# A change to a kernel

A Trainium2 kernel in raw Bass. Each change is traced through the code before it is run; then its result is given, and at the end why.

## The inputs

From the reference program:

~~~python
D_MODEL = 1024
BATCH = 1
SEQ = 512
DEPTH = 1
DEC_BATCH = 8
DEC_SEQ = 4
PAST_LEN = 2048
PAGE_SIZE = 128
D_MIX = D_MODEL
D_HGRN = D_MIX // 2
H_HGRN = 4
DK_HGRN = D_HGRN // H_HGRN
DV_HGRN = D_HGRN // H_HGRN
D_FOX = D_MIX - D_HGRN
H_FOX = 8
DH_FOX = D_FOX // H_FOX
D_FF = 2816
CHUNK_HGRN = 64
Q_BLOCK = 128
EPS = 1e-6
TINY = 1e-30
NEG = -1e30
D_IN = 4 * D_HGRN + 3 * D_FOX + H_FOX
kernel_name = 'hymba_hgrn2_fox_macaron_step'
_drawn_inputs = setup_inputs
def setup_inputs(seed: int = 0) -> dict:
    key = jax.random.key(seed)
    ks = jax.random.split(key, 24)
    n_pages = PAST_LEN // PAGE_SIZE
    n_used = DEC_BATCH * n_pages
    n_pool = n_used + max(1, n_used // 4)
    nrm = jax.random.normal
    f32 = jnp.float32
    page_table = jax.random.permutation(ks[0], n_pool)[:n_used].reshape(DEC_BATCH, n_pages).astype(jnp.int32)
    return {
        'x_prompt': nrm(ks[1], (BATCH, SEQ, D_MODEL), f32),
        'x_sample': nrm(ks[2], (DEC_BATCH, DEC_SEQ, D_MODEL), f32),
        'cache_k': nrm(ks[3], (DEPTH, n_pool, PAGE_SIZE, H_FOX, DH_FOX), f32),
        'cache_v': nrm(ks[4], (DEPTH, n_pool, PAGE_SIZE, H_FOX, DH_FOX), f32),
        'cache_logf': jax.nn.log_sigmoid(3.0 + nrm(ks[5], (DEPTH, n_pool, PAGE_SIZE, H_FOX), f32)),
        'state_hgrn': 0.5 * nrm(ks[6], (DEPTH, DEC_BATCH, H_HGRN, DK_HGRN, DV_HGRN), f32),
        'page_table': page_table,
        'norm_ffn1': 1.0 + 0.02 * nrm(ks[7], (DEPTH, D_MODEL), f32),
        'ffn1_w_in': nrm(ks[8], (DEPTH, D_MODEL, 2 * D_FF), f32) * D_MODEL ** -0.5,
        'ffn1_w_out': nrm(ks[9], (DEPTH, D_FF, D_MODEL), f32) * D_FF ** -0.5,
        'norm_mix': 1.0 + 0.02 * nrm(ks[10], (DEPTH, D_MODEL), f32),
        'w_in_mix': nrm(ks[11], (DEPTH, D_MODEL, D_IN), f32) * D_MODEL ** -0.5,
        'hgrn_lb': nrm(ks[12], (DEPTH, D_HGRN), f32),
        'fox_f_bias': 3.0 + 0.5 * nrm(ks[13], (DEPTH, H_FOX), f32),
        'hgrn_out_gain': 1.0 + 0.02 * nrm(ks[14], (DEPTH, D_HGRN), f32),
        'fox_out_gain': 1.0 + 0.02 * nrm(ks[15], (DEPTH, D_FOX), f32),
        'w_out_mix': nrm(ks[16], (DEPTH, D_MIX, D_MODEL), f32) * D_MIX ** -0.5,
        'norm_ffn2': 1.0 + 0.02 * nrm(ks[17], (DEPTH, D_MODEL), f32),
        'ffn2_w_in': nrm(ks[18], (DEPTH, D_MODEL, 2 * D_FF), f32) * D_MODEL ** -0.5,
        'ffn2_w_out': nrm(ks[19], (DEPTH, D_FF, D_MODEL), f32) * D_FF ** -0.5,
        'norm_final': 1.0 + 0.02 * nrm(ks[20], (D_MODEL,), f32),
    }
def setup_inputs(seed=0):
    import zlib
    import numpy as np
    out = dict(_drawn_inputs(seed))
    spreads = {}
    factors = {'norm_ffn1': 4.959,
     'hgrn_out_gain': 8.0,
     'fox_out_gain': 5.144,
     'norm_ffn2': 8.0,
     'norm_final': 2.963}
    for name, (base, spread) in spreads.items():
        noise = np.random.default_rng([zlib.crc32(name.encode()), seed]).standard_normal(out[name].shape)
        drawn = base * np.exp(spread * noise) if base else spread * noise
        out[name] = __import__('jax').numpy.asarray(drawn.astype(out[name].dtype))
    for name, factor in factors.items():
        out[name] = (out[name] * factor).astype(out[name].dtype)
    return out
~~~

## The kernel

This version passes the check below. Parts that the changes do not touch are left out, as marked.

~~~python
from contextlib import ExitStack
import numpy as np
import concourse.bass as bass
from concourse import mybir
F32 = mybir.dt.float32
F32R = mybir.dt.float32r
I32 = mybir.dt.int32
U8 = mybir.dt.uint8
ACT = mybir.ActivationFunctionType
ALU = mybir.AluOpType
AX_X = mybir.AxisListType.X
ds = bass.ds
P = 128
# ... lines 14 to 17 left out
SEQ = 512
DB, DS_ = 8, 4
NS = DB * DS_
T = SEQ + NS
# ... lines 22 to 26 left out
CHUNKS = (12, 10)
H_HG, H_FX, DH = 4, 8, 64
# ... lines 29 to 31 left out
PAGES, PAGE, N_POOL = 16, 128, 160
PAST = PAGES * PAGE
UC = 2 * P
# ... lines 35 to 37 left out
def build(nc, io):
    y_prompt, y_sample, k_prompt, v_prompt, lf_prompt, s_prompt, k_sample, v_sample, lf_sample, s_sample = io["outs"]
    ctx = ExitStack()
    with ctx:
        ROW = 4 * T
        X0 = (nc.sbuf_base + 63) // 64 * 64
        Z0 = X0 + KD * ROW
        T0 = Z0 + 2 * KD * ROW + 2 * CHUNKS[0] * ROW
# ... lines 46 to 48 left out
        def at(name, shape, dt, offset):
            size = int(np.prod(shape[1:])) * (1 if dt == U8 else 4)
            assert offset + size <= END, (name, offset + size, END)
            return nc.alloc_sbuf_tensor_at(name, shape, dt, offset=offset)
# ... lines 53 to 81 left out
        SQ_AT = top[0]
# ... lines 83 to 87 left out
        ident = const("ident", [P, P])
# ... lines 89 to 93 left out
        ffT = const("forgetT", [H_FX, T])
        ps = ctx.enter_context(nc.psum_tensor("ps", [P, 8, 512], F32))
        def sem(name):
            return ctx.enter_context(nc.semaphore(name))
# ... lines 98 to 140 left out
        N_TOK = [P] * TT + [NS]
# ... lines 142 to 149 left out
        T_Q, T_F, T_I, T_G, T_FQ, T_FK, T_FV = (4 * n for n in range(7))
# ... lines 151 to 153 left out
        NJ = D_FX // P
# ... lines 155 to 165 left out
        page_row = const("page_row", [1, P], I32)
# ... lines 167 to 173 stand in the diff
        mix_consts = sem("mix_consts")
        iota_done, mask_step = sem("iota_done"), sem("mask_step")
        lb_step = sem("lb_step")
        def mix_tile(base, i, parts=slice(0, P), cols=slice(0, T)):
            return pT[parts, ds(i + base, 1), cols].rearrange("p o t -> p (o t)")
        def nat(dst_prompt, dst_sample, i):
            if i < TT:
                return dst_prompt[0, 0, i * P:(i + 1) * P].rearrange("t h d -> t (h d)")
            return dst_sample[0].rearrange("b t h d -> (b t) (h d)")
# ... lines 183 to 211 left out
        def make_mix_consts(pool):
# ... lines 213 to 247 left out
            nc.gpsimd.affine_select(d_later[:, :].rearrange("p (b g) -> p b g", g=PAGES), d_later[:, :].rearrange(
                "p (b g) -> p b g", g=PAGES), pattern=[[PAGES, DB], [0, PAGES]], compare_op=ALU.is_ge, fill=0.0,
                base=PAGES - 1, channel_multiplier=-1).then_inc(const_done, 1)
            pool.wait_ge(const_done, 18)
            pool.sem_inc(mix_consts, 1)
        class Steps:
            def __init__(self, name, steps):
                self.sem, self.steps = sem(name), steps.split()
# ... lines 256 to 268 stand in the diff
        def unit_at(u):
# ... lines 270 to 281 stand in the diff
            return x + 1 + min(x + 1, KEYS_BY_SCALAR), max(0, x + 1 - KEYS_BY_SCALAR)
        M_AT = [RING + n * 4 * SLOT for n in range(6)]
        G_AT = [a + 4 * KD * UC for a in M_AT]
        class Area:
            def __init__(self, start, size):
                self.top, self.end = start, start + size
            def take(self, name, shape, dt=F32):
                t = at(name, shape, dt, self.top)
                self.top += (int(np.prod(shape[1:])) * 4 + 31) // 32 * 32
                assert self.top <= self.end, (name, self.top - self.end)
                return t
# ... lines 293 to 299 stand in the diff
        d_p = area.take("d_prob", [P, 4 * PAGE])
# ... lines 301 to 312 stand in the diff
        h_Q = [area.take(f"h_q{n}", [P, SEQ]) for n in range(2)]
        h_T = area.take("h_totals", [P, SEQ])
        h_v = area.take("h_values", [P, TT, P])
        h_sc = [area.take(f"h_scores{n}", [P, SEQ]) for n in range(2)]
        h_ss, h_ms, h_r, h_t = (area.take(f"h_norm_{n}", [P, TT]) for n in ("sum", "mean", "root", "step"))
# ... lines 318 to 320 left out
        area = Area(row(8), 4 * ROW)
        s_S0 = area.take("s_states", [P, H_HG, DB // 2, P])
        s_o = area.take("s_out", [P, P])
        area = Area(row(12), 4 * ROW)
# ... lines 325 to 332 left out
        s_T2, s_T4 = const("s_totals2", [P, H_HG * NS // 2]), const("s_totals4", [P, H_HG * NS // 4])
# ... lines 334 to 343 stand in the diff
        prob = [area.take(f"prob{j}", [P, SEQ]) for j in range(2)]
        probT = [area.take(f"probT{j}", [P, SEQ]) for j in range(2)]
        fx_max, fx_nmax, fx_sum = (area.take(f"fx_{n}", [P, 2, TT]) for n in ("max", "neg_max", "sum"))
        fx_inv = area.take("fx_inv", [P, TT])
# ... lines 348 to 360 left out
        d_row = const("d_same_row", [P, NR])
# ... lines 362 to 364 left out
        d_w = [at(f"d_weights{n}", [P, NR], F32, SQ_AT + 12 * P + 4 * NR * n) for n in range(2)]
        d_cqx = at("d_cum_pick", [P, DB, DS_], F32, SQ_AT + 12 * P + 8 * NR)
        assert 12 * P + 8 * NR + 4 * NS <= 4 * T
        d_causal = const("d_causal", [NR, DS_])
        d_mx = const("d_max", [P, 4])
        d_sm = const("d_shift", [P, 4])
# ... lines 371 to 377 stand in the diff
        h_pe = Steps("hg_pe", "vt kt state out yt")
# ... lines 379 to 389 left out
        k_stored = [sem("k_stored0"), sem("k_stored1")]
# ... lines 391 to 397 stand in the diff
        hh_hi, hh_lo = sem("hg_out_hi"), sem("hg_out_lo")
# ... lines 399 to 402 left out
        dk_landed = [sem(f"dk_landed{n}") for n in range(K_RING)]
        dv_landed = [sem(f"dv_landed{n}") for n in range(V_RING)]
        sfx_landed = [sem(f"sfx_landed{n}") for n in range(2)]
        d_zero, dq_done = sem("d_zero"), sem("dq_done")
        kT_done, kc_act, kc_dve, qk_done, sb_done, new_done = (sem(n) for n in (
            "kT_done", "kc_act", "kc_dve", "qk_done", "sb_done", "new_done"))
        sn_done, snm_done, mx_step, mxT_done, top_step, topB_done, dd_step, de_done = (sem(n) for n in (
            "sn_done", "snm_done", "mx_step", "mxT_done", "top_step", "topB_done", "dd_step", "de_done"))
        dexp = [sem("dexp_a"), sem("dexp_b")]
        ls_step, lsB_done, w_step = sem("ls_step"), sem("lsB_done"), sem("w_step")
        pt_done, pt_copied = [sem("pt_done_a"), sem("pt_done_b")], [sem("pt_copied_a"), sem("pt_copied_b")]
        pv_done, oc_done = sem("pv_done"), [sem("oc_a"), sem("oc_b")]
        oT_done, oF_done = sem("oT_done"), sem("oF_done")
# ... lines 416 to 440 left out
        def suffix_store(sp):
            sp.wait_ge(suf_ready, 1)
            for r in range(8):
                page, quad = 2 * (r // 4) + r % 2, r % 4 // 2
                sp.dma_start(suf_d[:, quad, :, page, :], d_inc[r:P:8, :, :]).then_inc(suf_stored, 16)
        def gates_vector(dve):
# ... lines 447 to 450 left out
            for i in range(H_HG):
# ... lines 452 to 468 stand in the diff
        def states_in(sp, hb):
            for h in range(H_HG):
                sp.dma_start(s_S0[:, h, :, :], io["state_hgrn"][0, hb * 4:hb * 4 + 4, h].rearrange("b k v -> k b v"))\
                    .then_inc(S0_landed, 16)
        def states_out(sp, hb, h):
# ... lines 474 to 495 stand in the diff
            for b in range(2):
                suffix_load(sp, b)
            for x in range(TURNS):
# ... lines 499 to 522 stand in the diff
                for hb in range(2):
# ... lines 524 to 529 left out
                if x == 10:
                    sp.wait_ge(s_act.sem, s_act.after("vn"))
                    sp.dma_start(nat(v_prompt, v_sample, TT), d_vn[0:NS, :]).then_inc(v_stored, 16)
# ... lines 533 to 535 left out
                        sp.dma_start(s_prompt[0, 0, h], h_S[:, TT - 1, :]).then_inc(S_stored, 16)
# ... lines 537 to 549 stand in the diff
            sp.wait_ge(k_stored[1], 16 * 2)
            sp.wait_ge(v_stored, 16 * (TT + 1))
            sp.wait_ge(lf_stored, 32)
# ... lines 553 to 629 left out
        def states_tensor(pe, x):
# ... lines 631 to 702 left out
            if 0 <= c < 2 * TT + 1:
# ... lines 704 to 707 left out
                src, i = (T_FK, c) if c < TT + 1 else (T_FV, c - TT - 1)
# ... lines 709 to 712 left out
        def fox_scores_tensor(pe, x):
            for u in range(UNITS):
                if x != unit_at(u):
                    continue
                h, r = divmod(u, 3)
                j = h % 2
# ... lines 719 to 725 stand in the diff
                    pe.wait_ge(hp_done, 8 * H_HG)
                c0 = 0
                for t in UNIT_TILES[r]:
                    pe.matmul(ps[:, B_L, c0:c0 + (t + 1) * P], q_aug[j][:, t * P:(t + 1) * P], k_aug[j][:, 0:(t + 1) * P],
                              start=True, stop=True, skip_group_check=True).then_inc(fs_done, 1)
                    c0 += (t + 1) * P
        def fox_tensor(pe, x):
# ... lines 733 to 739 stand in the diff
                        if u >= 12:
                            pe.wait_ge(fn_lo, u // 6 - 1)
                    else:
                        pe.wait_ge(kv_copied, 2 * TT + 1)
# ... lines 744 to 750 stand in the diff
                            pe.wait_ge(fo_scaled, 2 * h)
# ... lines 752 to 761 left out
            for j in range(NJ):
                if x == NORM_AT[j] + 6 - 2 * (j == NJ - 1):
                    pe.wait_ge(fn_v, 6 * j + 6)
                    pe.wait_ge(fpt_copied, min(UNITS, 6 * j + 12))
                    if j == NJ - 1:
                        pe.wait_ge(fn_lo, j)
# ... lines 768 to 774 stand in the diff
                return
            if x % 2 == 0:
                pe.wait_ge(dk_landed[n % K_RING], 64 * (n // K_RING + 1))
# ... lines 778 to 788 left out
        def rows_tensor(pe, x):
# ... lines 790 to 799 left out
            if x == 4 or (i == 1 and 1 <= b < DB):
                pe.wait_ge(dq_done, 2 * b + 2)
                if b == 0:
                    pe.wait_ge(dc_step, 13)
                    pe.wait_ge(lf_copied, 1)
                else:
                    pe.wait_ge(pt_copied[0], 2 * b)
                if b >= 3:
                    pe.wait_ge(oF_done, 2 * (b - 2))
                for j in range(NJ):
                    mm = pe.matmul(ps[0:NR, B_M, M_NEW:M_NEW + NS], d_q[b % 2][:, j * NR:(j + 1) * NR],
                                   pT[:, T_FK + j, SEQ:T], start=(j == 0), stop=(j == NJ - 1), skip_group_check=True)
                mm.then_inc(new_done, 1)
            if i == 2 and 1 <= b <= DB:
                pe.wait_ge(dexp[1], b)
                if b < DB:
                    pe.wait_ge(sn_done, b + 1)
                else:
                    pe.wait_ge(oF_done, 2 * (b - 2))
                for p in range(4):
                    mm = pe.transpose(ps[:, B_M, M_PT + p * 2 * NR:M_PT + (p + 1) * 2 * NR],
                                      d_p[2 * NR:P, p * PAGE:(p + 1) * PAGE], ident[2 * NR:P, 2 * NR:P])
                mm.then_inc(pt_done[1], 1)
            if i == 3 and 1 <= b <= DB:
                pe.wait_ge(mx_step, 8 * b)
                pe.wait_ge(pt_copied[1], b)
                pe.transpose(ps[0:1, B_M, M_MAX:M_MAX + P], d_mx[:, 2:3], ident[:, :]).then_inc(mxT_done, 1)
            if i == 4 and 1 <= b <= DB:
                pe.wait_ge(top_step, 2 * b)
                pe.matmul(ps[:, B_M, M_TOP:M_TOP + 1], d_top[:, :], ones[0:1, 0:1], start=True, stop=True,
                          skip_group_check=True).then_inc(topB_done, 1)
            if i == 5 and 1 <= b <= DB:
                pe.wait_ge(ls_step, 2 * b)
                pe.matmul(ps[:, B_M, M_SUM:M_SUM + 1], d_rows[:, :], d_ls[:, 3:4], start=True, stop=True,
                          skip_group_check=True).then_inc(lsB_done, 1)
            if i == 6 and b < DB:
                pe.wait_ge(dexp[0], 2 * b + 2)
                if b:
                    pe.wait_ge(w_step, 2 * b)
                for p in range(4):
                    pe.transpose(ps[:, B_M, M_PT + p * 2 * NR:M_PT + (p + 1) * 2 * NR],
                                 d_p[0:2 * NR, p * PAGE:(p + 1) * PAGE], ident[0:2 * NR, 0:2 * NR])
                pe.transpose(ps[0:NS, B_M, M_PTN:M_PTN + NR], d_pn[:, :], ident[0:NR, 0:NR]).then_inc(pt_done[0], 1)
            for c in range(DB):
                if x == OUT_AT[c]:
                    pe.wait_ge(oc_done[0], c + 1)
                    pe.wait_ge(oc_done[1], c + 1)
                    pe.wait_ge(w_step, 2 * c + 2)
                    if c < 6:
                        pe.wait_ge(pt_copied[0], 2 * b + 2)
                    elif c == 6:
                        pe.wait_ge(w_step, 2 * DB)
# ... lines 852 to 861 stand in the diff
                b, s = divmod(n, SETS)
                half, pp = divmod(s, 2)
                for q in range(2):
                    g = 2 * half + q
                    mm = pe.matmul(ps[g * NR:(g + 1) * NR, B_S, pp * 2 * PAGE:(pp + 1) * 2 * PAGE],
                                   d_q[b % 2][:, j * NR:(j + 1) * NR], d_kT[:, y % 2, k, q * 2 * PAGE:(q + 1) * 2 * PAGE],
# ... lines 868 to 874 stand in the diff
                        pe.wait_ge(oc_done[half], b)
# ... lines 876 to 886 stand in the diff
# ... lines 887 to 899 left out
            if active:
                scores(y, 1)
                b, i = divmod(y, 8)
                if i % 4 == 3:
# ... lines 904 to 908 left out
                    rows = slice(half * 2 * NR, (half + 1) * 2 * NR)
                    pe.matmul(ps[rows, B_S, :], d_bias[0:NR, rows], d_sfx[b % 2][0:NR, :], start=False, stop=True,
                              skip_group_check=True).then_inc(sb_done, 1)
        def mix_tensor(pe):
# ... lines 913 to 919 stand in the diff
                    pe.wait_ge(d_zero, 4)
                    pe.wait_ge(f_ready, 2 * H_HG)
                products_tensor(pe, x)
# ... lines 923 to 928 stand in the diff
            pe.wait_ge(fn_lo, NJ + 1)
# ... lines 930 to 960 left out
        def states_scalar(act, x):
# ... lines 962 to 981 left out
            if x == 27:
                act.wait_ge(s_dve.sem, s_dve.after("r4"))
                go(s_y[:, :], s_o[:, :], ACT.Copy, scale=s_r[:, 0:1])
            c = x - KV_AT - 1
# ... lines 986 to 994 stand in the diff
                    dst = v_nat[:, c - TT - 1, :]
                n = N_TOK[c % (TT + 1)] if c < TT + 1 else P
                nc.scalar.activation(dst, ps[0:n, B_D, :], ACT.Copy).then_inc(kv_copied, 1)
        def fox_stage_scalar(act, x):
            for h in range(H_FX):
                if x == (FOX_AT - 2 if h < 2 else unit_at(3 * (h - 2) + 2) + 1):
                    j = h % 2
                    if h < 2:
                        act.wait_ge(aug_const, 8)
                    else:
                        act.wait_ge(fs_done, 4 * (h - 1))
                    nc.scalar.activation(q_aug[j][0:DH, :], pT[j * DH:(j + 1) * DH, T_FQ + h // 2, 0:SEQ], ACT.Copy,
# ... lines 1007 to 1013 stand in the diff
                        act.wait_ge(fpv_done, u - 1)
                    nc.scalar.activation(probT[u % 2][:, 0:n], ps[:, B_D, 0:n], ACT.Copy).then_inc(fpt_copied, 1)
            for j in range(NJ):
                if x == NORM_AT[j] + 7 - 2 * (j == NJ - 1):
                    act.wait_ge(fn_T, j + 1)
                    nc.scalar.activation(o_hi[:, H_HG + j, 0:SEQ], ps[:, B_D, :], ACT.Copy, scale=fx_gain[:, j:j + 1])\
# ... lines 1020 to 1026 stand in the diff
                        act.wait_ge(fpt_done, u - 1)
# ... lines 1028 to 1048 left out
        def decode_scalar(act, x):
# ... lines 1050 to 1059 left out
            def copy_key(k):
                act.wait_ge(kT_done, 2 * x + k + 1)
                if x >= 2:
                    act.wait_ge(qk_done, 2 * (x - 1))
                nc.scalar.activation(d_kT[:, x % 2, k, :], ps[:, B_KT + k, :], ACT.Copy).then_inc(kc_act, 1)
            def probabilities(b, half):
# ... lines 1066 to 1069 left out
                rows = slice(half * 2 * NR, (half + 1) * 2 * NR)
                nc.scalar.activation(d_p[rows, :], ps[rows, B_S, :], ACT.Exp, bias=d_sm[rows, 1:2],
                                     accum_out=d_ls[rows, 0:1]).then_inc(dexp[half], 1)
                if half == 0:
                    nc.scalar.activation(d_pn[:, :], d_pn[:, :], ACT.Exp, bias=d_sm[0:NR, 1:2],
                                         accum_out=d_ls[0:NR, 1:2]).then_inc(dexp[0], 1)
            def copy_probsT(b, half):
# ... lines 1077 to 1079 left out
                nc.scalar.activation(d_pT[b % 2][:, half, :, :].rearrange("s p r -> s (p r)"),
                                     ps[:, B_M, M_PT:M_PT + 8 * NR], ACT.Copy).then_inc(pt_copied[half], 1)
                if half == 0:
                    nc.scalar.activation(d_pTn[b % 2][0:NS, :], ps[0:NS, B_M, M_PTN:M_PTN + NR], ACT.Copy)\
# ... lines 1084 to 1096 stand in the diff
                probabilities(b - 1, 1)
            for c in range(DB):
# ... lines 1099 to 1108 stand in the diff
                copy_probsT(b - 1, 1)
            if i == 3 and b + 1 < DB:
                query(b + 1)
# ... lines 1112 to 1118 stand in the diff
                nc.scalar.activation(fx_t[:, :], fx_t[:, :], ACT.Exp).then_inc(fx_step, 1)
                act.wait_ge(fx_step, 4)
                nc.scalar.activation(fx_t[:, :], fx_t[:, :], ACT.Ln, bias=1.0).then_inc(fx_step, 1)
# ... lines 1122 to 1148 left out
        def forget_vector(dve, x):
            if x == 0:
                dve.wait_ge(ff_ready, 1)
                nc.vector.tensor_scalar(fx_z[:, :], ffT[:, :], f_bias[:, 0:1], None, ALU.add).then_inc(fx_step, 1)
                dve.wait_ge(fx_step, 1)
                nc.vector.tensor_scalar(fx_t[:, :], fx_z[:, :], -1.0, None, ALU.mult).then_inc(fx_step, 1)
                dve.wait_ge(fx_step, 2)
                nc.vector.tensor_tensor(fx_t[:, :], fx_t[:, :], fx_z[:, :], ALU.min).then_inc(fx_step, 1)
            if x == 1:
                dve.wait_ge(fx_step, 5)
                nc.vector.scalar_tensor_tensor(fx_lf[:, :], fx_z[:, :], 0.0, fx_t[:, :], ALU.min,
                                               ALU.subtract).then_inc(fx_step, 1)
                dve.wait_ge(fx_step, 6)
# ... lines 1162 to 1169 stand in the diff
                                      ident[0:H_FX, 0:H_FX].rearrange("k (o h) -> k o h", o=1)
                                      .to_broadcast([H_FX, P // H_FX, H_FX])).then_inc(dc_step, 1)
                nc.vector.tensor_reduce(d_selx[:, :], ident[:, :].rearrange("p (a h) -> p a h", h=H_FX), AX_X, ALU.add)\
# ... lines 1173 to 1353 left out
        def fox_stage_vector(dve, x):
            for h in range(H_FX):
                if x == (FOX_AT - 2 if h < 2 else unit_at(3 * (h - 2) + 2) + 1):
                    j = h % 2
                    if h < 2:
                        dve.wait_ge(aug_const, 8)
                    else:
                        dve.wait_ge(fs_done, 4 * (h - 1))
                    nc.vector.tensor_copy(k_aug[j][0:DH, :], pT[j * DH:(j + 1) * DH, T_FK + h // 2, 0:SEQ])\
# ... lines 1363 to 1369 stand in the diff
                    dve.wait_ge(fpv_done, 3 * h + 3)
                    nc.vector.tensor_tensor(o_nat[:, :, h * DH:(h + 1) * DH],
                                            ps[:, B_C, 0:TT * DH].rearrange("p (t d) -> p t d", d=DH),
# ... lines 1373 to 1379 stand in the diff
                        c1 = c0 + (t + 1) * P
                        dve.wait_ge(fs_done, TT * h + UNIT_TILES[r][-1] + 1)
# ... lines 1382 to 1424 left out
        def decode_vector(dve, x):
# ... lines 1426 to 1459 left out
            if i == 3 and 1 <= b <= DB:
# ... lines 1461 to 1464 left out
                nc.vector.tensor_copy(d_top[:, NR:P].rearrange("o (g r) -> o g r", r=NR),
                                      d_top[:, 0:NR].rearrange("o (g r) -> o g r", g=1).to_broadcast([1, 3, NR]))\
                    .then_inc(top_step, 1)
# ... lines 1468 to 1471 left out
            if i == 5 and 1 <= b <= DB:
                dve.wait_ge(lsB_done, b)
                nc.vector.reciprocal(d_ls[:, 4:5], ps[:, B_M, M_SUM:M_SUM + 1]).then_inc(w_step, 1)
# ... lines 1475 to 1482 stand in the diff
                    for p in range(2):
                        half = slice(p * DH, (p + 1) * DH)
                        src = ps[half, B_M, M_OUT:M_OUT + P].rearrange("d (j t a q) -> d j t a q", j=NJ, t=DS_, q=2)
                        for j in range(NJ):
                            op = nc.vector.tensor_copy(oF[half, T_FV + j, SEQ + c * DS_:SEQ + (c + 1) * DS_],
                                                       src[:, j, :, j, p])
                        op.then_inc(oF_done, 1)
# ... lines 1490 to 1610 left out
        def mix_gpsimd(pool):
            pool.wait_ge(ff_done, 1)
            nc.gpsimd.memset(d_vn[:, :], 0.0).then_inc(dvn_zero, 1)
            for x in range(TURNS):
                levels_gpsimd(pool, x)
                states_gpsimd(pool, x)
                if x == FOX_AT - 5:
                    pool.wait_ge(h_pe.sem, h_pe.after("vt", H_HG - 1))
                    for j in range(2):
                        nc.gpsimd.memset(q_aug[j][:, :], 0.0).then_inc(aug_const, 1)
# ... lines 1621 to 1628 stand in the diff
                src = io["x_prompt"][0, i * P:(i + 1) * P, :] if i < TT else io["x_sample"].rearrange("b t d -> (b t) d")
                sp.dma_start(x_nat[0:N_TOK[i], i, :], src).then_inc(x_landed[i], 16)
            sp.dma_start(gains[:, 0, :], io["norm_ffn1"][0].rearrange("(k p) -> p k", p=P),
# ... lines 1632 to 2072 left out
_OUTS = [(1, SEQ, D), (DB, DS_, D), (1, 1, SEQ, H_FX, DH), (1, 1, SEQ, H_FX, DH), (1, 1, SEQ, H_FX),
         (1, 1, H_HG, P, P), (1, DB, DS_, H_FX, DH), (1, DB, DS_, H_FX, DH), (1, DB, DS_, H_FX), (1, DB, H_HG, P, P)]
def kernel(**inputs):
# ... lines 2076 to 2078 left out
    arrays, io = {}, {}
# ... lines 2080 to 2082 left out
        io[name] = nc.dram_tensor(f"in_{name}", a.shape, mybir.dt.from_np(a.dtype), kind="ExternalInput").ap()
    io["outs"] = [nc.dram_tensor(f"out_{i}", s, F32, kind="ExternalOutput").ap() for i, s in enumerate(_OUTS)]
# ... lines 2085 to 2087 left out
~~~

## The check

Each version is built for the chip and then run in the instruction-level simulator with its race detector on. The run must end, and the outputs must be finite and agree with the reference within bounds. A version can fail by a data race, a semaphore race, a deadlock, NaN or inf, wrong values, a read of memory that it has not written, or a refusal by the build. The simulator fills memory that was never written with NaN and refuses most reads of bytes that still belong to an earlier tile. The race detector takes semaphore waits and drains, with what follows from them, as order. Queue order serves between TensorE's matmuls and transposes, except in the row-tile case below; on another engine it does not order a compute instruction's write after an earlier compute instruction's read, whatever the distance. It also counts as data races, when nothing orders them, two engines on one PSUM bank and 32-partition quadrant, reads included; two matmuls from different row tiles of one tiling mode into one bank and quadrant; and two Pool instructions in which different Q7 cores both read or both write the same 16 partitions, the cores being counted from each operand's start partition. A wait on an engine's compute instruction covers its earlier compute instructions. Most reads of SBUF or PSUM bytes last written under another tensor's name are refused, padding included.

## Change 1, to the kernel above

~~~diff
--- before.py
+++ after.py
@@ -167,7 +167,6 @@
         settled = const("settled", [P, NL + 4])
         bmask = const("bmask", [NS, DB])
         bmask4 = const("bmask_heads", [P, DB])
-        cum_d = nc.dram_tensor("cum_scratch", (2, H_FX, SEQ), F32, kind="Internal").ap()
         suf_d = nc.dram_tensor("suffix_scratch", (DB * 2, 2, H_FX, 4, PAGE), F32, kind="Internal").ap()
         gates_done = sem("gates_done")
         const_done = sem("const_done")
@@ -256,13 +255,14 @@
             def after(self, step, turn=0):
                 return turn * len(self.steps) + (self.steps.index(step) + 1)
         SETS, SET_PAGES = 4, 4
-        K_RING, V_RING = 3, 6
+        K_RING, V_RING = 3, 7
         HEAD_AT = [2 + 8 * i for i in range(H_HG)]
-        FOX_AT = 38
+        FOX_AT = 37
         UNIT_TILES = ((0, 1), (2,), (3,))
         UNITS = H_FX * len(UNIT_TILES)
         TURNS = 76
         KEYS_BY_SCALAR = 36
+        AUG_Q, AUG_K, AUG = slice(64, 64 + H_FX), slice(96, 96 + H_FX), 96 + H_FX
         B_KT, B_S, B_O, B_M, B_L, B_C, B_D = 0, 2, 3, 4, 5, 6, 7
         M_NEW, M_CUM, M_LF, M_PT, M_PTN, M_MAX, M_TOP, M_SUM, M_OUT = 0, 0, 64, 0, 256, 0, 0, 0, 0
         NR = DS_ * H_FX
@@ -270,12 +270,23 @@
             return FOX_AT + u + u // 6
         def value_turn(b, half, k):
             if b == DB - 1:
-                return 8 * b + (10 if half == 0 else 14) + k
-            return 8 * b + (13 if half == 0 else 17) + k
+                return 8 * b + (9 if half == 0 else 11) + k // 2
+            return 8 * b + (9 if half == 0 else 13) + k
         VALUE_PAIRS = sorted(((b, half, k) for b in range(DB) for half in range(2) for k in range(4)),
                              key=lambda v: (value_turn(*v), v))
         def values_of(x):
             return [(w, v) for w, v in enumerate(VALUE_PAIRS) if value_turn(*v) == x]
+        LATE_SET = 29
+        LATE_PAIRS = [VALUE_PAIRS.index((DB - 1, 0, k)) for k in range(2)]
+        RING_PAIRS = [w for w in range(len(VALUE_PAIRS)) if w not in LATE_PAIRS]
+        FREED_BY = dict(zip(RING_PAIRS, RING_PAIRS[V_RING:]))
+        def value_slot(w):
+            if w in LATE_PAIRS:
+                n = LATE_SET % K_RING
+                half = 2 * LATE_PAIRS.index(w)
+                return d_k[n][:, half:half + 2, :], dk_landed[n], 64 * (LATE_SET // K_RING + 2)
+            r = RING_PAIRS.index(w)
+            return d_v[r % V_RING], dv_landed[r % V_RING], 32 * (r // V_RING + 1)
         def values_through(b, half):
             return 2 * VALUE_PAIRS.index((b, half, 3)) + 2
         def keys_copied(x):
@@ -293,7 +304,7 @@
         def row(n):
             return Z0 + n * ROW
         d_k = [at(f"d_keys{n}", [P, SET_PAGES, D_FX], F32, M_AT[n]) for n in range(K_RING)]
-        d_v = [at(f"d_values{n}", [P, 2, D_FX], F32, G_AT[n]) for n in range(V_RING)]
+        d_v = [at(f"d_values{n}", [P, 2, D_FX], F32, (G_AT + [T0 + 4 * D_FX])[n]) for n in range(V_RING)]
         d_kT = at("d_keysT", [P, 2, 2, SET_PAGES * PAGE], F32, M_AT[3])
         area = Area(M_AT[4], 4 * KD * UC)
         d_sfx = [area.take(f"d_suffix{n}", [P, 4 * PAGE]) for n in range(2)]
@@ -301,12 +312,12 @@
         tmp = area.take("mix_tmp", [P, SEQ])
         area = Area(M_AT[5], 4 * KD * UC)
         d_pT = [area.take(f"d_probT{n}", [P, 2, 4, 2 * NR]) for n in range(2)]
-        d_o = area.take("d_out", [P, D_FX])
+        d_o = [area.take("d_out0", [P, D_FX]), at("d_out1", [P, D_FX], F32, T0)]
         d_q = [area.take(f"d_queries{n}", [P, NJ * (NR + 2)]) for n in range(2)]
         d_pn = area.take("d_prob_new", [NR, NS])
         d_pTn = [area.take(f"d_probT_new{n}", [P, NR]) for n in range(2)]
-        fx_z, fx_t, fx_lf, fx_cum, fx_ncum = (at(f"forget_{n}", [H_FX, T], F32, G_AT[i]) for i, n in enumerate(
-            ("z", "t", "log", "cum", "neg_cum")))
+        fx_z, fx_t, fx_lf = (at(f"forget_{n}", [H_FX, T], F32, G_AT[i]) for i, n in enumerate(("z", "t", "log")))
+        fx_cum = ffT
         lf_nat = at("lf_nat", [P, TT + 1, H_FX], F32, G_AT[5])
         area = Area(row(0), 8 * ROW)
         h_K = [area.take(f"h_k{n}", [P, SEQ]) for n in range(2)]
@@ -334,10 +345,10 @@
         s_sc = const("s_scores", [NS, H_HG * NS])
         s_ss, s_ms, s_r, s_t = (const(f"s_norm_{n}", [P, 1]) for n in ("sum", "mean", "root", "step"))
         v_nat = at("v_nat", [P, TT, D_FX], F32, row(8))
-        k_st = [at(f"k_staged{n}", [P, D_FX], F32, row(12) + n * 4 * D_FX) for n in range(2)]
+        k_st = [at(f"k_staged{n}", [P, D_FX], F32, row(12) + n * 4 * D_FX) for n in range(4)]
         area = Area(row(2 * KD + T_I), 4 * ROW)
-        q_aug = [area.take(f"q_aug{j}", [97, SEQ]) for j in range(2)]
-        k_aug = [area.take(f"k_aug{j}", [97, SEQ]) for j in range(2)]
+        q_aug = [area.take(f"q_aug{j}", [AUG, SEQ]) for j in range(2)]
+        k_aug = [area.take(f"k_aug{j}", [AUG, SEQ]) for j in range(2)]
         area = Area(row(2 * KD + T_F), 4 * ROW)
         o_nat = area.take("o_nat", [P, TT, D_FX])
         area = Area(row(2 * KD + T_Q), 4 * ROW)
@@ -371,7 +382,6 @@
         d_ls = const("d_sums", [P, 8])
         fx_step = sem("fx_step")
         lft_done, lf_copied, lf_stored = sem("lft_done"), sem("lf_copied"), sem("lf_stored")
-        cum_stored = sem("cum_stored")
         hk_ready, hq_upd, hk_upd, hT_upd, hl_done, hp_done = (sem(f"hg_{n}") for n in (
             "k_ready", "q_updated", "k_updated", "totals", "level_done", "picked"))
         sc_zero = sem("sc_zero")
@@ -391,7 +401,7 @@
         v_stored = sem("v_stored")
         aug_const = sem("aug_const")
         q_staged, k_staged = sem("q_staged"), sem("k_staged_s")
-        cum_landed = [sem("cum_landed0"), sem("cum_landed1")]
+        head_rows = sem("head_rows")
         fs_done, fs_masked, fs_max, fs_exp = (sem(n) for n in ("fs_done", "fs_masked", "fs_max", "fs_exp"))
         fpt_done, fpt_copied, fpv_done, fo_scaled = (sem(n) for n in ("fpt_done", "fpt_copied", "fpv_done", "fo_scaled"))
         fn_sq, fn_v, fn_a, fn_T, fn_hi, fn_lo = (sem(n) for n in ("fn_sq", "fn_v", "fn_a", "fn_T", "fn_hi", "fn_lo"))
@@ -452,17 +462,20 @@
                 f = mix_tile(T_F, i)
                 dve.wait_ge(f_ready, i + 1)
                 nc.vector.tensor_scalar(f, f, TINY, None, ALU.max).then_inc(f_ready, 1)
-        def page_loads(sp, index, cache, dst, landed):
-            _, pages = nc.values_load_multi_w_load_instructions(
-                page_row[0:1, index], engines=(mybir.EngineType.SP,), min_val=0, max_val=N_POOL - 1)
-            for m, page in enumerate(pages):
-                sp.dma_start(dst[:, m, :], cache[0, ds(page, 1)].rearrange("o s h d -> (o s) (h d)")).then_inc(landed, 16)
-        def key_set(sp, n):
-            page_loads(sp, ds(n * SET_PAGES, SET_PAGES), io["cache_k"], d_k[n % K_RING], dk_landed[n % K_RING])
-        def value_pair(sp, w):
+        def page_load(sp, page, cache, dst, landed):
+            sp.dma_start(dst, cache[0, ds(page, 1)].rearrange("o s h d -> (o s) (h d)")).then_inc(landed, 16)
+        def key_set(sp, n, pages):
+            b, s = divmod(n, SETS)
+            if s == 0:
+                _, pages[b] = nc.values_load_multi_w_load_instructions(
+                    page_row[0:1, ds(b * PAGES, PAGES)], engines=(mybir.EngineType.SP,), min_val=0, max_val=N_POOL - 1)
+            for m in range(SET_PAGES):
+                page_load(sp, pages[b][s * SET_PAGES + m], io["cache_k"], d_k[n % K_RING][:, m, :], dk_landed[n % K_RING])
+        def value_pair(sp, w, pages):
             b, half, k = VALUE_PAIRS[w]
-            page_loads(sp, ds(b * PAGES + 8 * half + 4 * (k // 2) + k % 2, 2, 2), io["cache_v"], d_v[w % V_RING],
-                       dv_landed[w % V_RING])
+            dst, landed, _ = value_slot(w)
+            for q in range(2):
+                page_load(sp, pages[b][8 * half + 4 * (k // 2) + 2 * q + k % 2], io["cache_v"], dst[:, q, :], landed)
         def suffix_load(sp, b):
             sp.dma_start(d_sfx[b % 2][0:NR, :], suf_d[2 * b:2 * b + 2].rearrange("a q h p s -> (a q h) (p s)"))\
                 .then_inc(sfx_landed[b % 2], 16)
@@ -474,22 +487,13 @@
             sp.wait_ge(s_dve.sem, s_dve.after(f"S{hb}{h}"))
             sp.dma_start(s_sample[0, hb * 4:hb * 4 + 4, h].rearrange("b k v -> k b v"), s_S0[:, h, :, :])\
                 .then_inc(Sn_stored, 16)
-        def cum_rows(sp, h):
-            j = h % 2
-            if h < 2:
-                sp.wait_ge(aug_const, 4)
-            else:
-                sp.wait_ge(fs_done, 4 * (h - 1))
-            sp.dma_start(q_aug[j][64:65, :], cum_d[0, h:h + 1, :]).then_inc(cum_landed[j], 16)
-            sp.dma_start(k_aug[j][96:97, :], cum_d[1, h:h + 1, :]).then_inc(cum_landed[j], 16)
-        def mix_early_sync(sp):
+        def mix_sync(sp):
+            pages = {}
             sp.wait_ge(w_lo_ready, 2 * P_MIX_OUT)
             for n in range(2):
-                key_set(sp, n)
+                key_set(sp, n, pages)
             sp.wait_ge(mm_done, 2 * P_MIX_OUT - 1)
-            key_set(sp, 2)
-        def mix_sync(sp):
-            mix_early_sync(sp)
+            key_set(sp, 2, pages)
             sp.wait_ge(ff_done, 1)
             states_in(sp, 0)
             sp.wait_ge(suf_stored, 16 * 8)
@@ -499,24 +503,24 @@
                 b, i = divmod(x, 8)
                 if x % 2 and x // 2 + K_RING < DB * SETS:
                     sp.wait_ge(kT_done, 2 * x + 2)
-                    key_set(sp, x // 2 + K_RING)
-                if x == 3:
-                    sp.wait_ge(fx_step, 8)
-                    sp.dma_start(cum_d[0], fx_cum[:, 0:SEQ]).then_inc(cum_stored, 16)
-                    sp.dma_start(cum_d[1], fx_ncum[:, 0:SEQ]).then_inc(cum_stored, 16)
+                    key_set(sp, x // 2 + K_RING, pages)
+                if x == 4:
                     sp.wait_ge(lf_copied, 1)
                     sp.dma_start(lf_prompt[0, 0].rearrange("(i p) h -> p i h", p=P), lf_nat[:, 0:TT, :],
                                  allow_slow_non_contiguous=True).then_inc(lf_stored, 16)
                     sp.dma_start(lf_sample[0].rearrange("b t h -> (b t) h"), lf_nat[0:NS, TT, :]).then_inc(lf_stored, 16)
-                if x == 5:
-                    sp.wait_ge(cum_stored, 32)
-                    sp.wait_ge(lf_stored, 32)
-                if 5 <= x < 5 + V_RING:
-                    value_pair(sp, x - 5)
+                if 4 <= x < 4 + V_RING:
+                    if x == 4 + 5:
+                        sp.wait_ge(lf_stored, 32)
+                    value_pair(sp, x - 4, pages)
                 for w, _ in values_of(x):
-                    if w + V_RING < len(VALUE_PAIRS):
+                    if w in FREED_BY:
                         sp.wait_ge(pv_done, 2 * w + 2)
-                        value_pair(sp, w + V_RING)
+                        value_pair(sp, FREED_BY[w], pages)
+                if x == 60:
+                    sp.wait_ge(kT_done, 4 * (LATE_SET + 1))
+                    for w in LATE_PAIRS:
+                        value_pair(sp, w, pages)
                 if i == 1 and 2 <= b + 1 < DB:
                     sp.wait_ge(sb_done, 2 * b)
                     suffix_load(sp, b + 1)
@@ -537,13 +541,10 @@
                 c = x - KV_AT - 2
                 if 0 <= c < TT + 1:
                     sp.wait_ge(kv_copied, c + 1)
-                    sp.dma_start(nat(k_prompt, k_sample, c), k_st[c % 2][0:N_TOK[c], :]).then_inc(k_stored[c % 2], 16)
+                    sp.dma_start(nat(k_prompt, k_sample, c), k_st[c % 4][0:N_TOK[c], :]).then_inc(k_stored[c % 2], 16)
                 elif TT + 1 <= c < 2 * TT + 1:
                     sp.wait_ge(kv_copied, c + 1)
                     sp.dma_start(nat(v_prompt, v_sample, c - TT - 1), v_nat[:, c - TT - 1, :]).then_inc(v_stored, 16)
-                for h in range(H_FX):
-                    if x == (FOX_AT - 3 if h < 2 else unit_at(3 * (h - 2) + 2) + 1):
-                        cum_rows(sp, h)
             sp.wait_ge(kT_done, 4 * DB * SETS)
         def mix_stores_waited(sp):
             sp.wait_ge(k_stored[0], 16 * 3)
@@ -719,7 +720,7 @@
                 if r == 0:
                     pe.wait_ge(q_staged, h + 1)
                     pe.wait_ge(k_staged, h + 1)
-                    pe.wait_ge(cum_landed[j], h // 2 * 32 + 32)
+                    pe.wait_ge(head_rows, 2 * h + 2)
                 if u:
                     pe.wait_ge(fs_exp, TT * h + UNIT_TILES[r][0])
                 else:
@@ -733,7 +734,7 @@
             for u in range(UNITS):
                 h, r = divmod(u, 3)
                 tiles = UNIT_TILES[r]
-                if x == unit_at(u) + 1:
+                if x == unit_at(u) + 2:
                     pe.wait_ge(fs_exp, TT * h + tiles[-1] + 1)
                     if u:
                         pe.wait_ge(fpt_copied, u)
@@ -744,7 +745,7 @@
                     for k in range(sum(t + 1 for t in tiles)):
                         mm = pe.transpose(ps[:, B_D, k * P:(k + 1) * P], prob[u % 2][:, k * P:(k + 1) * P], ident[:, :])
                     mm.then_inc(fpt_done, 1)
-                if x == unit_at(u) + 2:
+                if x == unit_at(u) + 3:
                     pe.wait_ge(fpt_copied, u + 1)
                     if r == 0:
                         if h:
@@ -768,7 +769,7 @@
                     for t in range(TT):
                         mm = pe.transpose(ps[:, B_D, t * P:(t + 1) * P], o_nat[:, t, j * P:(j + 1) * P], ident[:, :])
                     mm.then_inc(fn_T, 1)
-        NORM_AT = [unit_at(6 * j + 5) + 3 for j in range(NJ)]
+        NORM_AT = [unit_at(6 * j + 5) + 4 for j in range(NJ)]
         def keys_tensor(pe, x):
             n = x // 2
             if n >= DB * SETS:
@@ -852,10 +853,10 @@
                     else:
                         pe.wait_ge(oF_done, 2 * c)
                     for j in range(NJ):
-                        mm = pe.matmul(ps[:, B_M, M_OUT + j * NR:M_OUT + (j + 1) * NR], d_o[:, j * P:(j + 1) * P],
+                        mm = pe.matmul(ps[:, B_M, M_OUT + j * NR:M_OUT + (j + 1) * NR], d_o[c % 2][:, j * P:(j + 1) * P],
                                        d_w[c % 2][:, :], start=True, stop=True, skip_group_check=True)
                     mm.then_inc(oT_done, 1)
-        OUT_AT = [8 * b + 23 for b in range(DB - 2)] + [70, 75]
+        OUT_AT = [8 * b + 23 for b in range(DB - 2)] + [71, 75]
         def products_tensor(pe, x):
             def scores(y, k):
                 n, j = y // 2, 2 * (y % 2) + k
@@ -868,7 +869,8 @@
                                    start=(j == 0), stop=False, skip_group_check=True)
                 mm.then_inc(qk_done, 1)
             def values(w, b, half, k):
-                pe.wait_ge(dv_landed[w % V_RING], 32 * (w // V_RING + 1))
+                src, landed, count = value_slot(w)
+                pe.wait_ge(landed, count)
                 if k == 0:
                     pe.wait_ge(pt_copied[half], (2 * b + 2) if half == 0 else b + 1)
                     if b:
@@ -876,11 +878,11 @@
                     if half == 0 and b == 0:
                         pe.wait_ge(s_act.sem, s_act.after("vn"))
                 for q in range(2):
-                    g = 2 * half + q
+                    g = 2 * (1 - half) + q
                     out = ps[g * NR:(g + 1) * NR, B_O, :]
-                    if g == 0 and k == 3:
+                    if half == 0 and q == 0 and k == 3:
                         pe.matmul(out, d_pTn[b % 2][:, :], d_vn[:, :], start=False, stop=False, skip_group_check=True)
-                    pe.matmul(out, d_pT[b % 2][:, half, k, q * NR:(q + 1) * NR], d_v[w % V_RING][:, q, :], start=(k == 0),
+                    pe.matmul(out, d_pT[b % 2][:, half, k, q * NR:(q + 1) * NR], src[:, q, :], start=(k == 0),
                               stop=(k == 3), skip_group_check=True).then_inc(pv_done, 1)
             y = x - 1
             active = 0 <= y < 2 * DB * SETS
@@ -913,7 +915,6 @@
             pe.wait_ge(drained, 2 * P_MIX_OUT)
             for x in range(TURNS):
                 levels_tensor(pe, x)
-                fox_scores_tensor(pe, x)
                 keys_tensor(pe, x)
                 rows_tensor(pe, x)
                 if x == 0:
@@ -923,6 +924,7 @@
                 heads_tensor(pe, x)
                 states_tensor(pe, x)
                 fox_tensor(pe, x)
+                fox_scores_tensor(pe, x)
             pe.wait_ge(fs_v, 1)
             pe.matmul(ps[:, B_L, 0:NJ * NS], two_heads[:, :], fs_q[:, :, :].rearrange("p j t -> p (j t)"), start=True,
                       stop=True).then_inc(fs_ss, 1)
@@ -986,9 +988,9 @@
             if 0 <= c < 2 * TT + 1:
                 act.wait_ge(kvt_done, c + 1)
                 if c < TT + 1:
-                    if c >= 2:
-                        act.wait_ge(k_stored[c % 2], 16 * (c // 2))
-                    dst = k_st[c % 2][0:N_TOK[c], :]
+                    if c == 4:
+                        act.wait_ge(k_stored[0], 32)
+                    dst = k_st[c % 4][0:N_TOK[c], :]
                 else:
                     if c == TT + 1:
                         act.wait_ge(Sn_stored, 16 * 2 * H_HG)
@@ -1007,7 +1009,7 @@
                                          scale=SCALE).then_inc(q_staged, 1)
         def fox_copy_scalar(act, x):
             for u in range(UNITS):
-                if x == unit_at(u) + 2:
+                if x == unit_at(u) + 3:
                     n = sum(t + 1 for t in UNIT_TILES[u % 3]) * P
                     act.wait_ge(fpt_done, u + 1)
                     if u >= 2:
@@ -1020,7 +1022,7 @@
                         .then_inc(fn_hi, 1)
         def fox_scalar(act, x):
             for u in range(UNITS):
-                if x == unit_at(u):
+                if x == unit_at(u) + 1:
                     h, r = divmod(u, 3)
                     c0 = 0
                     if u >= 2:
@@ -1084,13 +1086,17 @@
                         .then_inc(pt_copied[0], 1)
             def copy_out(b, half):
                 act.wait_ge(pv_done, values_through(b, half))
-                if b:
-                    act.wait_ge(oT_done, b)
-                rows = slice(half * 2 * NR, (half + 1) * 2 * NR)
-                nc.scalar.activation(d_o[rows, :], ps[rows, B_O, :], ACT.Copy).then_inc(oc_done[half], 1)
+                if b >= 2:
+                    act.wait_ge(oT_done, b - 1)
+                rows = slice((1 - half) * 2 * NR, (2 - half) * 2 * NR)
+                nc.scalar.activation(d_o[b % 2][rows, :], ps[rows, B_O, :], ACT.Copy).then_inc(oc_done[half], 1)
             if x == 0:
                 act.wait_ge(d_zero, 4)
                 query(0)
+            if x < 2 * DB * SETS:
+                copy_key(0)
+                if x < KEYS_BY_SCALAR:
+                    copy_key(1)
             if i == 5 and b < DB:
                 probabilities(b, 0)
             if i == 1 and 1 <= b <= DB:
@@ -1099,10 +1105,6 @@
                 for half in range(2):
                     if x == COPY_AT[c][half]:
                         copy_out(c, half)
-            if x < 2 * DB * SETS:
-                copy_key(0)
-                if x < KEYS_BY_SCALAR:
-                    copy_key(1)
             if i == 6 and b < DB:
                 copy_probsT(b, 0)
             if i == 2 and 1 <= b <= DB:
@@ -1112,7 +1114,7 @@
             if i == 4 and 1 <= b <= DB:
                 act.wait_ge(dd_step, b)
                 nc.scalar.activation(d_sm[:, 3:4], d_sm[:, 2:3], ACT.Exp, scale=-1.0).then_inc(de_done, 1)
-        COPY_AT = [(8 * b + 17, 8 * b + 21) for b in range(DB - 1)] + [(71, 74)]
+        COPY_AT = [(8 * b + 13, 8 * b + 17) for b in range(DB - 1)] + [(68, 70)]
         def forget_scalar(act, x):
             if x == 0:
                 act.wait_ge(fx_step, 3)
@@ -1162,8 +1164,6 @@
                 dve.wait_ge(mix_consts, 1)
                 nc.vector.tensor_tensor_scan(fx_cum[:, :], fx_reset[:, :], fx_lf[:, :], 0.0, ALU.mult,
                                              ALU.add).then_inc(fx_step, 1)
-                dve.wait_ge(fx_step, 7)
-                nc.vector.tensor_scalar(fx_ncum[:, :], fx_cum[:, :], -1.0, None, ALU.mult).then_inc(fx_step, 1)
         def rows_vector(dve, x):
             if x == 2:
                 nc.vector.tensor_copy(d_e8[:, :].rearrange("k (a h) -> k a h", h=H_FX),
@@ -1363,7 +1363,7 @@
                         .then_inc(k_staged, 1)
         def fox_vector(dve, x):
             for h in range(H_FX):
-                if x == unit_at(3 * h + 2) + 3:
+                if x == unit_at(3 * h + 2) + 4:
                     dve.wait_ge(fs_exp, TT * h + TT)
                     nc.vector.reciprocal(fx_inv[:, :], fx_sum[:, h % 2, :]).then_inc(fo_scaled, 1)
                     dve.wait_ge(fo_scaled, 2 * h + 1)
@@ -1373,7 +1373,7 @@
                                             fx_inv[:, :].rearrange("p (t o) -> p t o", o=1).to_broadcast([P, TT, DH]),
                                             ALU.mult).then_inc(fo_scaled, 1)
             for u in range(UNITS):
-                if x == unit_at(u):
+                if x == unit_at(u) + 1:
                     h, r = divmod(u, 3)
                     c0 = 0
                     for t in UNIT_TILES[r]:
@@ -1475,8 +1475,12 @@
                 dve.wait_ge(w_step, 2 * b - 1)
                 if b >= 3:
                     dve.wait_ge(oT_done, b - 2)
-                nc.vector.tensor_scalar(d_w[(b - 1) % 2][:, :], d_row[:, :], d_ls[:, 4:5], d_sm[:, 3:4], ALU.mult,
-                                        ALU.mult).then_inc(w_step, 1)
+                for half in range(2):
+                    src = slice(half * 2 * NR, (half + 1) * 2 * NR)
+                    dst = slice((1 - half) * 2 * NR, (2 - half) * 2 * NR)
+                    op = nc.vector.tensor_scalar(d_w[(b - 1) % 2][dst, :], d_row[src, :], d_ls[src, 4:5], d_sm[src, 3:4],
+                                                 ALU.mult, ALU.mult)
+                op.then_inc(w_step, 1)
             for c in range(DB):
                 if x == OUT_AT[c]:
                     dve.wait_ge(oT_done, c + 1)
@@ -1621,8 +1625,16 @@
                         nc.gpsimd.memset(k_aug[j][:, :], 0.0).then_inc(aug_const, 1)
                     pool.wait_ge(aug_const, 4)
                     for j in range(2):
-                        nc.gpsimd.memset(q_aug[j][96:97, :], 1.0).then_inc(aug_const, 1)
-                        nc.gpsimd.memset(k_aug[j][64:65, :], 1.0).then_inc(aug_const, 1)
+                        nc.gpsimd.tensor_copy(q_aug[j][AUG_Q, :], fx_cum[:, 0:SEQ]).then_inc(aug_const, 1)
+                        nc.gpsimd.tensor_scalar(k_aug[j][AUG_K, :], fx_cum[:, 0:SEQ], -1.0, None, ALU.mult)\
+                            .then_inc(aug_const, 1)
+                for h in range(H_FX):
+                    if x == (FOX_AT - 4 if h < 2 else unit_at(3 * (h - 2) + 2) + 1):
+                        if h >= 2:
+                            pool.wait_ge(fs_done, 4 * (h - 1))
+                        picked = ident[0:H_FX, h:h + 1].to_broadcast([H_FX, SEQ])
+                        nc.gpsimd.tensor_copy(k_aug[h % 2][AUG_Q, :], picked).then_inc(head_rows, 1)
+                        nc.gpsimd.tensor_copy(q_aug[h % 2][AUG_K, :], picked).then_inc(head_rows, 1)
         @block.sync
         def _(sp):
             for i in range(TT + 1):
~~~

### Trace

1. Hunks in order.
- `cum_d` removed.
- `V_RING` 6→7, `FOX_AT` 38→37; `AUG_Q`=64:72, `AUG_K`=96:104, `AUG`=104.
- New `value_turn`, `LATE_PAIRS`, `FREED_BY`, `value_slot`.
- `d_values6` at `T0+2048`; `d_out1` at `T0`; `fx_cum = ffT`; `fx_ncum` removed.
- `k_st` 2→4 buffers; `q_aug`/`k_aug` 104 partitions.
- `cum_stored`, `cum_landed` removed; `head_rows` added.
- Page numbers: 16 loaded per batch, kept in `pages`.
- `mix_sync`: `cum_rows` removed, value loads from turn 4, late pairs at turn 60, stores from `k_st[c % 4]`.
- PE: waits on `head_rows`; fox turns +1; `NORM_AT` +4; `d_o[c % 2]`; `OUT_AT[6]`=71; `B_O` quadrants swapped; scores last in the turn.
- ACT: `k_stored` wait; fox turns; `copy_out`; `copy_key` first; `COPY_AT`.
- DVE: eighth `fx_step` increment removed; fox turns; `d_w` in two halves.
- Pool: four copies from `fx_cum`; one-hot rows from `ident`.

2. Value ring. Turns: b=0 gives 9..12 and 13..16; b=6 gives 57..64; b=7 gives 65,65,66,66,67,67,68,68. So w=8b+4·half+k, `LATE_PAIRS`=[56,57], and the ring has 62 entries. First fills w=0..6 go out at turns 4..10 and are awaited at 32. `FREED_BY`: 0→7 (slot 0, count 64), 49→58 (r=56, slot 0, count 288 = nine loads), 54→63 (r=61, slot 5). Can a refill overtake its reader? `sp.wait_ge(pv_done, 2 * w + 2)` follows both matmuls of w, and those follow PE's wait on the earlier count. Buffer and semaphore are both ordered.

3. Late pairs. Slot 29%3=2 receives sets 2,5,…,29: ten sets, 640. Two pairs add 64, giving 704 = `64 * (9 + 2)`, and both pairs wait for the full 704. The loads follow `kT_done` ≥ 120, which is set 29 transposed, so PE's wait at 640 has passed. Sets 30 and 31 use slots 0 and 1. The bytes are written and read as `d_keys2`.

4. Early overwrites of `G_AT`, now without the waits on `fx_step` 8 and `cum_stored`. Pairs 0 and 1 cover `fx_z` and `fx_t`, last read by the instruction that writes `fx_lf`; `sp.wait_ge(lf_copied, 1)` stands before them. The chain from `fx_lf` to `lf_copied` is left out. Pair 2 (turn 6) covers `fx_lf`, which the scan reads. At turn 5 SP waits for `kT_done` 12, PE's turn 5, after `pe.wait_ge(dc_step, 13)` at turn 4. DVE increments `dc_step` from turn 2, after the scan at turn 1, so the scan is covered. Pair 5 covers `lf_nat` behind `lf_stored` 32. No printed line waits for `fx_step` 8.

5. `fx_cum = ffT`. The scan overwrites `ffT`, read by step 1; `dve.wait_ge(fx_step, 6)` precedes it. Pool reads it at turn 32 with no `fx_step` wait. Is the scan ordered first? Pool waits for `h_pe.after("vt", H_HG - 1)`, a PE instruction of the head starting at turn 26, well after the `dc_step` 13 wait. The read is ordered through PE.

6. Pool rows. The memsets write partitions 64–79 from core 4 and 96–103 from core 6; the new copies write them from core 0. `pool.wait_ge(aug_const, 4)` separates the two. `aug_const` still totals 4+4=8. Reads of `fx_cum` and `ident[0:8]` start at partition 0, always core 0. For h=2, `fs_done` 4 is head 0's four matmuls; for h=7, 24 is head 5 complete. PE waits `head_rows` 2, 4, …, 16, and reaches `aug_const` 8 through `q_staged`. The product adds cum[h] at the query position from rows 64–71 and −cum[h] at the key position from rows 96–103; rows 72–95 are zero. All operands are SBUF and start at 0, 64 or 96. On a Pool copy between different start partitions the Trainium skill does not say; the check's wording counts cores per operand.

7. Fox turns. Exps move to 37+1=38, transposes to 39, copies to 40, `NORM_AT[0]` to 46: the old absolute turns. Scores u sit at the end of PE's turn `unit_at(u)` and wait for the exps of u−1 in ACT's turn `unit_at(u-1)+1`, the same turn or an earlier one. Those exps need scores from the previous PE turn. Staging at `unit_at(...)+1` waits on scores from the turn before, and head h starts at least three turns later. No cycle forms.

8. `B_O` and weights. Half 0 writes quadrants 2,3; half 1 writes 0,1. `copy_out(b, 0)` at turn 8b+13 reads rows 64:128 while PE writes rows 0:64, different quadrants, which the Trainium skill's "PSUM — Partial Sum Buffer" gives as allowed and as independent for accumulation. Each quadrant has `start=(k == 0)`; the `d_pTn` matmul joins half 0, q=0 (g=2). `d_w[dst]` takes `src` rows with the same swap; its input and both scalars start at one partition, and `w_step` sits on the second instruction, covering the first. Reuse of `B_O` waits for `oc_done[half]` b.

9. `d_o` and decode turns. Both halves fill all 128 rows of `d_o[b % 2]` before `oc_done` c+1 releases PE. `oT_done` b−1 frees the buffer of b−2: turn 23 before copy 29 (b=2), turn 63 before 68 (b=7). Turn 67 needs `pt_copied[1]` 8 (turn 66) and `oc_done[1]` 7 (turn 65). `OUT_AT[6]`=71 needs `w_step` 16 (turn 69). `copy_key` first needs PE's keys of turn x; the printed PE waits on `dexp` and `pt_copied` refer to earlier ACT turns. PE now waits for "vn" at turn 9, not 13; its producing turn is left out.

10. `k_st`. c=0..3 go to fresh buffers, 8192 bytes within 4·ROW=8704. c=4 reuses buffer 0 after `k_stored[0]` 32. Can other increments meet it? Only c=0 and c=2 are issued; store 4 waits for `kv_copied` 5. Final counts 48 and 32 match. Buffers 2 and 3 newly overlay bytes 4096–8191 of the `row(12)` area, whose tenants are left out.

11. `T0` to `T0+6144`: the layout lines 46–48 and 53–81 are left out. Registers: for b=1 to 6 `pages[b]` lives from turn 8b−5 to 8b+9, so at most two batches, 32 values, are live together; on the SP register count the Trainium skill does not say.

12. Weighing. The printed lines show no fault: counts agree, and each removed wait has a printed replacement or leaves with its buffer. The open points rest on unseen lines: the `T0` and `row(12)` overlays, the "vn" turn, register space. The riskiest new access is Pool's read of `fx_cum`, closed by `pool.wait_ge(h_pe.sem, h_pe.after("vt", H_HG - 1))`; next are the late loads into `d_keys2`, closed by `sp.wait_ge(kT_done, 4 * (LATE_SET + 1))`. The version should pass; a race on a new overlay is the likeliest alternative.

Verdict before the run: it passes the check (chance of passing: 66 in 100).

### Result

The version failed with a data race.

~~~text
RaceCondition: Single-core race (core 0)
WRITE(mix_projT_58) without proper synchronization with prior op WRITE(d_values6_116) that updates dv_landed6 to 80, but this WRITE only waited on dv_landed6 >= 64. The prior op is SDMA packets on HWDGE queue of SP (qSPDynamicHW) engines 0,1,2,3,4,5,6,7,8,9,10,11,12,13,14,15 (#230 on engine 0).
Prior Instruction I-1444 :  SP DMACopy wait:S[pv_done]>=28 out=[dt.float32@d_values6_116_set:[[1024, 128], [1, 512]], R64[SP_bcreg0_lo:SP_bcreg0_hi]] in=[dt.float32@in_cache_v_set:R[SP_tmp_1190][[512, 128], [1, 512]], R64[SP_bcreg0_lo:SP_bcreg0_hi]] queue=qSPDynamicHW mode=Copy oob_is_err=True cce_op=AluOpType.bypass single_packet=False ant_dge_precooked=True  update:S[dv_landed6]+=16
Current Instruction I-10727 : DVE TensorCopy wait:S[oT_done]>=1 out=[dt.float32@mix_projT_58_set+13568:[[15232, 64], [1, 4]]] in=[dt.float32@ps_set+2048:[[4096, 64], [8, 4]]] 
~~~

## Trying a fix

The message's DVE write, `oF` for c=0 at turn 23, starts at element 13568 = 24·544+512: row `T_FV`, column `SEQ` of `mix_projT`. `T0` is row 40; with `mix_projT` at row 16 (likely), this is `T0+2048`, where the change puts `d_values6`. The prior DMA waits for `pv_done` 28: pair 13 frees the slot for pair 20, whose first page raises `dv_landed6` from 64 to 80. DVE is ordered only after 64. The layout line is at fault; a wait would still let each overwrite the other. `kv` transposes also read `T_FV` prompt columns, likely after turn 23, so `d_out1` from turn 21 is the same slip. A repair must drop slot 6 and use `d_out1` only late: batch 7, whose copies start at turn 68. Earlier batches then share `d_out0`, with copies after `oT_done`.

~~~diff
--- before.py
+++ after.py
@@ -256,5 +256,5 @@
                 return turn * len(self.steps) + (self.steps.index(step) + 1)
         SETS, SET_PAGES = 4, 4
-        K_RING, V_RING = 3, 7
+        K_RING, V_RING = 3, 6
         HEAD_AT = [2 + 8 * i for i in range(H_HG)]
         FOX_AT = 37
@@ -305,5 +305,5 @@
             return Z0 + n * ROW
         d_k = [at(f"d_keys{n}", [P, SET_PAGES, D_FX], F32, M_AT[n]) for n in range(K_RING)]
-        d_v = [at(f"d_values{n}", [P, 2, D_FX], F32, (G_AT + [T0 + 4 * D_FX])[n]) for n in range(V_RING)]
+        d_v = [at(f"d_values{n}", [P, 2, D_FX], F32, G_AT[n]) for n in range(V_RING)]
         d_kT = at("d_keysT", [P, 2, 2, SET_PAGES * PAGE], F32, M_AT[3])
         area = Area(M_AT[4], 4 * KD * UC)
@@ -854,5 +854,5 @@
                         pe.wait_ge(oF_done, 2 * c)
                     for j in range(NJ):
-                        mm = pe.matmul(ps[:, B_M, M_OUT + j * NR:M_OUT + (j + 1) * NR], d_o[c % 2][:, j * P:(j + 1) * P],
+                        mm = pe.matmul(ps[:, B_M, M_OUT + j * NR:M_OUT + (j + 1) * NR], d_o[c // (DB - 1)][:, j * P:(j + 1) * P],
                                        d_w[c % 2][:, :], start=True, stop=True, skip_group_check=True)
                     mm.then_inc(oT_done, 1)
@@ -1087,8 +1087,8 @@
             def copy_out(b, half):
                 act.wait_ge(pv_done, values_through(b, half))
-                if b >= 2:
-                    act.wait_ge(oT_done, b - 1)
+                if 0 < b < DB - 1:
+                    act.wait_ge(oT_done, b)
                 rows = slice((1 - half) * 2 * NR, (2 - half) * 2 * NR)
-                nc.scalar.activation(d_o[b % 2][rows, :], ps[rows, B_O, :], ACT.Copy).then_inc(oc_done[half], 1)
+                nc.scalar.activation(d_o[b // (DB - 1)][rows, :], ps[rows, B_O, :], ACT.Copy).then_inc(oc_done[half], 1)
             if x == 0:
                 act.wait_ge(d_zero, 4)
@@ -1115,5 +1115,5 @@
                 act.wait_ge(dd_step, b)
                 nc.scalar.activation(d_sm[:, 3:4], d_sm[:, 2:3], ACT.Exp, scale=-1.0).then_inc(de_done, 1)
-        COPY_AT = [(8 * b + 13, 8 * b + 17) for b in range(DB - 1)] + [(68, 70)]
+        COPY_AT = [(8 * b + 16, 8 * b + 17) for b in range(DB - 1)] + [(68, 70)]
         def forget_scalar(act, x):
             if x == 0:
~~~

No value load touches `mix_projT` any more. Six slots keep the counts, since `FREED_BY` and `value_slot` follow `V_RING`. Copy b at turn 8b+16 waits for the output product at 8b+15 and precedes the next values at 8b+17, so no cycle forms. `d_out1` ends at `T0+2048`, short of the sample columns, and its writes follow PE's turn 66. Risks are unseen late uses of `T0`, the `row(12)` overlay of `k_st`, and fox turns that the run never reached. Chance of passing: 70 in 100.

The patched version passed the check.

The run confirms that the value slots and batch 7's `d_out1` are free of races; nothing ran on a chip. The patch cures the fault. It gives up the seventh slot, the second output buffer for batches 0 to 6, and three of the four turns by which change 1 had moved their half-0 copies earlier. "A repair must drop slot 6" is too strong: free bytes elsewhere would serve. That `d_out1` fails from turn 21 is a guess at the left-out `kv` lines, not tested alone.

## Why change 1 failed

The rule comes from the message: an SP DMA's write and a later DVE write to the same bytes need a wait between them. The Trainium skill's "DMA: Bandwidth & Descriptors" names a DMA's completion semaphore as the ordering an author has. The same `oF` copy stands in the kernel before the change, where every value slot lay in `G_AT`. A chip would be harmed in either order: the output or the cached values are overwritten (not run).

The trace in hindsight. Step 11 left the deciding point open: "`T0` to `T0+6144`: the layout lines 46–48 and 53–81 are left out." That is true, but it stopped there although the definition of `T0` is printed. `2 * CHUNKS[0] * ROW` puts it 24 rows past `row(2 * KD)`, `T_FV` is 24, and the areas at `row(2 * KD + T_Q)`, `T_F` and `T_I` suggest where the projection tiles sit. The line that places `mix_projT` is left out, so its row is inferred; the message itself shows that the two tensors overlap. The `oF` columns from `SEQ` then begin at `T0`+2048 (j=0) and `T0`+4224 (j=1), both inside `d_values6`.

Step 12's "The printed lines show no fault" and "The version should pass" are false, though it did name an overlay race as the likeliest alternative. Its other open points (the `row(12)` overlay, the "vn" turn, registers) proved harmless in the check: the patched version leaves those lines as they were and passes.

To carry over. When a change places a buffer at a hand-computed SBUF offset, convert that offset into the units of the existing layout and list every tensor slice that is read, written or still needed there during the buffer's life, including narrow column ranges such as `SEQ:T`.
